# Hybrid encoder layer: adaptive norm, windowed attention, long convolution, gated projection

A Trainium2 kernel in Tile, and a series of changes to it. Each change is traced through the code, then its result is given.

The kernel normalises 128-row tiles of `x`, transposes them on PE, and applies a scale and shift held in `mods`, whose sums `mods_step` forms from `w_ada` partly by matmuls into `ps_s` and partly by VectorE sums in `acc` and `prod`. The result is kept as a high part `hTh` and a low part `hTl`, and `proj` multiplies both by split weights, 24 matmuls per 512-column PSUM tile. Hyena filters are generated and transformed into `h_dram`; `long_conv` then transforms data through `split_product` and multiplies the result by them, with short-lived tiles in `fft`, `hy` and `hy2`. Attention, the remaining gates and the output projection follow in later pools. Tile derives every semaphore from the tile accesses and gives each tag a fixed number of slots, so once the slots are taken a tile's first write waits until an earlier tile of the tag has been released.

## The inputs

The reference program's inputs, by name, type and shape:

~~~text
x: float32 [1, 1024, 1024]
c: float32 [1, 1024]
w_ada: float32 [1, 1024, 3072]
b_ada: float32 [1, 3072]
w_in: float32 [1, 1024, 9216]
b_in: float32 [1, 9216]
conv_w: float32 [1, 3, 1536]
conv_b: float32 [1, 1536]
filt_w1: float32 [1, 33, 64]
filt_b1: float32 [1, 64]
filt_w2: float32 [1, 64, 64]
filt_b2: float32 [1, 64]
filt_w3: float32 [1, 64, 64]
filt_b3: float32 [1, 64]
filt_w4: float32 [1, 64, 2048]
filt_freq: float32 [1, 64]
filt_bias: float32 [1, 2, 512]
w_proj_attn: float32 [1, 512, 1024]
w_proj_hyena: float32 [1, 512, 1024]
w_out: float32 [1, 1024, 1024]
b_out: float32 [1, 1024]
ln_g: float32 [1, 1024]
ln_b: float32 [1, 1024]
~~~

## The kernel

This version passes the check below. Parts that the changes do not touch are left out, as marked.

~~~python
import math
from contextlib import ExitStack
import numpy as np
import concourse.bass as bass
import concourse.tile as tile
from concourse import mybir
from concourse._compat import with_exitstack
F32 = mybir.dt.float32
F32R = mybir.dt.float32r
AF = mybir.ActivationFunctionType
ALU = mybir.AluOpType
PSUM = bass.MemoryType.PSUM
DRAM = bass.MemoryType.DRAM
P = 128
S = 1024
D = 1024
KT = D // P
N_HEADS = 8
HD = 64
NB = 2048
NEG = -8e30
ALPHA = 2.0 ** 0.25
C_Q, C_K, C_V = 0, 1536, 3072
C_GA, C_HY, C_GH, C_RA, C_RH = 4608, 5120, 6656, 7168, 8192
_p = np.arange(P)
B_OF_P = 16 * (_p % 8) + 4 * ((_p // 8) % 4) + _p // 32
N_EARLY = 13
SUB = (0, 0)
SX_BUFS = 3
PE_ROWS = 6
XT = 4
WA = 5
FILLS = (3, 3, 4, 4)
GATES = (0, 1, 2)
PAIRS = 7
V_BUFS = 2
WPRE = (9,9)
POK = ((4,), (2, 5))
LNA = (0, 0, 0, 0, 0, 0, 0, 0)
MLP = (0, 0, 0, 0, 0, 0, 0, 0)
RES = (12, 14, 6, 15, 7, 11, 3)
HIGH = 20000
def _split(t):
    def r12(x):
        m, e = np.frexp(x)
        return np.ldexp(np.round(m * 4096) / 4096, e)
    h = r12(t)
    return h.astype(np.float32), r12(t - h).astype(np.float32)
def _dft_tables():
# ... lines 50 to 53 left out
    con0 = np.zeros((P, 8, P), np.float32)
    for n, j in enumerate(RES):
        m = b[:, None] * j + 16 * b[:, None] * k2[None, :]
        th = 2 * np.pi * (m % NB) / NB
        for i, t in enumerate((np.cos(th), np.sin(th))):
            flt[:, 4 * n + 2 * i], flt[:, 4 * n + 2 * i + 1] = _split(t)
        th = 2 * np.pi * ((m + j * k2[None, :]) % NB) / NB
        for i, t in enumerate((np.cos(th), np.sin(th))):
            con[:, 4 * n + 2 * i], con[:, 4 * n + 2 * i + 1] = _split(t)
    k = np.arange(64)
    alt = np.where(B_OF_P % 2 == 0, 1.0, -1.0)
    for i, k1 in enumerate((0, 8)):
        th = 2 * np.pi * ((b[:, None] * (k1 + 16 * k[None, :])) % NB) / NB
        rows = slice(64 * i, 64 * i + 64)
        c, sn = np.cos(th), -np.sin(th)
        ci, si = 2 * np.cos(th) / NB, -2 * np.sin(th) / NB
        if i == 0:
            sn[:, 0] = alt
            ci[:, 0] = 1 / NB
            si[:, 0] = alt / NB
        for m, (f, v) in enumerate(((c, ci), (sn, si))):
            t = 28 + 4 * m + 2 * i
            flt[:, t, rows], flt[:, t + 1, rows] = _split(f)
# ... lines 77 to 79 left out
def _filter_positions():
    n = 128 * np.arange(16)[:, None] + B_OF_P[None, :]
    t = np.where(n < S, n, NB - n)
    return n, np.where(n == S, 0, t)
# ... lines 84 to 113 left out
def _constants():
    flt, con, con0 = _dft_tables()
    featT, dec = _filter_tables()
    return {
        "t_flt": flt,
        "t_con": con,
        "t_con0": con0,
        "t_feat": featT,
        "t_dec": dec,
        "t_attn": _attn_tables(),
        "t_eye": np.eye(P, dtype=np.float32),
    }
def _a_view(ap):
    return ap.rearrange("p (t r i) -> p t r i", t=8, r=16)
def hybrid_encoder(tc, A, dbg=None):
    ctx = ExitStack()
    with ctx:
        _body(ctx, tc, A, dbg or {})
def _body(ctx, tc, A, dbg):
    nc = tc.nc
    V, ACT, PO, PE, SY = nc.vector, nc.scalar, nc.gpsimd, nc.tensor, nc.sync
    stop = dbg.get("stop")
    HEADS = (slice(0, 64), slice(64, 128))
    cst = ctx.enter_context(tc.tile_pool(name="cst", bufs=1, reuse_waits="tile"))
    dram = ctx.enter_context(tc.tile_pool(name="dram", bufs=1, space=DRAM))
    hctx = ctx.enter_context(ExitStack())
    wraw = ctx.enter_context(tc.tile_pool(name="wraw", bufs=2, reuse_waits="tile"))
    wsp = ctx.enter_context(tc.tile_pool(name="wsp", bufs=2, reuse_waits="tile"))
    hpool = hctx.enter_context(tc.tile_pool(name="hpool", bufs=1, reuse_waits="tile"))
    ps_w = ctx.enter_context(tc.tile_pool(name="ps_w", bufs=3, space=PSUM, reuse_waits="tile"))
    ident = cst.tile([P, P], F32, name="ident")
    SY.dma_start(ident, A["t_eye"])
    cols = cst.tile([P, 152], F32, name="cols")
    epsc = cst.tile([P, 16], F32, name="epsc")
    V.memset(epsc[:, 0:8], 1e-5)
    V.memset(epsc[:, 8:16], -0.5)
    ones = cst.tile([P, 1], F32, name="ones")
    V.memset(ones, 1.0)
    BIN, CW, CB, BADA, CC = 0, 72, 108, 120, 144
    hTh = hpool.tile([P, KT, S], F32R, name="hTh")
    hTl = hpool.tile([P, KT, S], F32R, name="hTl")
    mods = cst.tile([P, 16], F32, name="mods")
    hbias = cst.tile([P, 72], F32, name="hbias")
    h_dram = dram.tile([2, 2, P, 8, 2, 256], F32, name="h_dram")
    h0_dram = dram.tile([2, 2, P, 256], F32, name="h0_dram")
    yh_d = dram.tile([4, P, S], F32, name="yh_d")
    ya_d = dram.tile([4, P, S], F32, name="ya_d")
    r_d = dram.tile([16, P, S], F32, name="r_d")
    stat_d = dram.tile([4, S, 4], F32, name="stat_d")
    wt_d = dram.tile([4, 32, P], F32, name="wt_d")
    gate_d = dram.tile([1, D], F32, name="gate_d")
    x_rows = A["x"][0].rearrange("(i r) d -> r i d", r=16)
    o_rows = A["out"][0].rearrange("(i r) d -> r i d", r=16)
    def nat(ridx):
        return 4 * (ridx % 4) + ridx // 4
    w_in = A["w_in"][0]
    def split_w(src):
        k = src.shape[1]
        wh = wsp.tile([P, KT, P], F32R, name="wh", tag="wh")
        wl = wsp.tile([P, KT, P], F32R, name="wl", tag="wl")
        ACT.copy(wh[:, :k, :], src)
        PO.tensor_tensor(wl[:, :k, :], src, wh[:, :k, :].bitcast(F32), ALU.subtract)
        return wh, wl
    def load_w(src):
        raw = wraw.tile([P, KT, P], F32, name="wr", tag="wr")
        k = src.shape[0] // P
        SY.dma_start(raw[:, :k, :], src.rearrange("(k p) n -> p k n", p=P))
        return raw[:, :k, :]
    ready = {}
    def proj(n0, evac):
        wh, wl = ready.pop(n0, None) or split_w(load_w(w_in[:, n0 : n0 + P]))
        for half in range(2):
            ps = ps_w.tile([P, 512], F32, name="pj", tag="mm")
            sl = slice(512 * half, 512 * half + 512)
            ops = [(w, h, kt) for kt in range(KT) for w, h in ((wh, hTh), (wh, hTl), (wl, hTh))]
            for i, (w, h, kt) in enumerate(ops):
                PE.matmul(ps, w[:, kt, :], h[:, kt, sl], start=i == 0, stop=i == len(ops) - 1)
            evac(half, ps, cols[:, BIN + n0 // P : BIN + n0 // P + 1])
    def silu_tile(n0, sg, th_tile):
        hb = hbias[:, n0 // P : n0 // P + 1]
        def evac(half, ps, bias):
            sl = slice(512 * half, 512 * half + 512)
            th = th_tile()
            ACT.activation(th, ps, AF.Tanh, bias=hb, scale=0.5)
            ACT.activation(sg[:, sl], ps, AF.Identity, bias=hb, scale=0.5)
            V.scalar_tensor_tensor(sg[:, sl], th, 1.0, sg[:, sl], ALU.add, ALU.mult)
        proj(n0, evac)
        return sg
    def gate_r(j, pool):
        n0 = C_RA + P * j
        def evac(half, ps, bias):
            th = pool.tile([P, 512], F32, name="thr", tag="thr", bufs=2)
            ACT.activation(th, ps, AF.Tanh, bias=hbias[:, n0 // P : n0 // P + 1], scale=0.5)
            SY.dma_start(r_d[j][:, 512 * half : 512 * half + 512], th)
        proj(n0, evac)
    with ExitStack() as st:
        fpool = ExitStack()
        fl = fpool.enter_context(tc.tile_pool(name="fl", bufs=1, reuse_waits="tile", side="right"))
        w4p = fpool.enter_context(tc.tile_pool(name="w4p", bufs=1, reuse_waits="tile", side="right"))
        dkp = fpool.enter_context(tc.tile_pool(name="dkp", bufs=2, reuse_waits="tile", side="right"))
        fft = st.enter_context(tc.tile_pool(name="fft", bufs=PAIRS, reuse_waits="tile"))
        ps_z = st.enter_context(tc.tile_pool(name="ps_z", bufs=3, space=PSUM, reuse_waits="tile"))
        ps_x = st.enter_context(tc.tile_pool(name="ps_x", bufs=2, space=PSUM, reuse_waits="tile"))
        W = 256
        R2 = math.sqrt(0.5)
        CO, SI = math.cos(math.pi / 8), math.sin(math.pi / 8)
        TN = SI / CO
        def pair():
            return fft.tile([P, 2, W], F32, name="f", tag="f")
        def new():
            return pair()[:, 0, :]
        sx = ExitStack()
        sp = sx.enter_context(tc.tile_pool(name="st", bufs=1, reuse_waits="tile"))
        spx = sx.enter_context(tc.tile_pool(name="stx", bufs=2, reuse_waits="tile"))
        rows = sp.tile([P, 2, P], F32, name="rows")
# ... lines 229 to 234 left out
        w23 = fl.tile([P, 2, P], F32, name="w23")
        w1 = fl.tile([66, P], F32, name="w1")
        PO.memset(w23, 0.0)
        PO.memset(w1, 0.0)
        hid = [fl.tile([P, 4, 256], F32R, name="hid", tag=f"hid{e}") for e in range(2)]
        fcol = fl.tile([P, 8], F32, name="fcol")
        frow = fl.tile([4, 2, HD], F32, name="frow")
        xT = sp.tile([P, KT, S], F32, name="xT")
        acc = sp.tile([P, D], F32, name="acc")
        ps_s = [ps_z.tile([P, 512], F32, name="ps_s", tag="z") for _ in range(2)]
        prod = sp.tile([P, D], F32, name="prod")
        def mods_step(kt):
            wa = [spx.tile([P, D], F32, name="wa", tag="wa", bufs=WA) for _ in range(2)]
            cc = cols[:, CC + kt : CC + kt + 1]
            for h, dst, k0 in ((0, acc, 0), (1, prod, PE_ROWS)):
                SY.dma_start(wa[h], A["w_ada"][0][P * kt : P * kt + P, D * h : D * h + D])
                if kt == k0:
                    V.tensor_scalar(dst, wa[h], cc, None, ALU.mult)
                elif kt > k0:
                    V.scalar_tensor_tensor(dst, wa[h], cc, dst, ALU.mult, ALU.add)
                else:
                    for q in range(2):
                        PE.matmul(ps_s[q][0:1, :], cc, wa[h][:, 512 * q : 512 * q + 512], start=kt == 0, stop=kt == k0 - 1)
        def load_x(t):
            xt = spx.tile([P, D], F32, name="xt", tag="xt", bufs=XT)
            for e in range(2):
                SY.dma_start(xt[64 * e : 64 * e + 64, :], x_rows[nat(2 * t + e)])
            return xt
        def hidden():
            SY.dma_start(frow[0:1], A["filt_freq"].unsqueeze(1).to_broadcast([1, 2, HD]))
            for l in range(3):
                SY.dma_start(frow[l + 1 : l + 2], A[f"filt_b{l + 1}"].unsqueeze(1).to_broadcast([1, 2, HD]))
            for e, h in enumerate(HEADS):
                SY.dma_start(w1[33 * e : 33 * e + 33, h], A["filt_w1"][0])
                SY.dma_start(w23[h, 0, h], A["filt_w2"][0])
                SY.dma_start(w23[h, 1, h], A["filt_w3"][0])
            px = ps_x.tile([P, 512], F32, name="px", tag="px")
            PE.transpose(px[:, 0:4], frow.rearrange("l e k -> l (e k)"), ident[0:4, 0:4])
            V.tensor_copy(fcol[:, 0:4], px[:, 0:4])
            MAGIC = 1.5 * 2.0 ** 23
            P1 = 6.28125
            P2 = 2 * math.pi - P1
            PI_IN = float(np.nextafter(np.float32(math.pi), np.float32(0)))
            hq = [None, None]
            yield
            for l in range(3):
                for b in range(2):
                    px = ps_x.tile([P, 512], F32, name="px", tag="px")
                    if l == 0:
                        feat = sp.tile([66, 512], F32, name="feat", tag="feat", bufs=2)
                        for e in range(2):
                            SY.dma_start(feat[33 * e : 33 * e + 33], A["t_feat"][:, S * e + 512 * b : S * e + 512 * b + 512])
                        PE.matmul(px, w1, feat, start=True, stop=True)
                    else:
                        PE.matmul(px, w23[:, l - 1, :], hq[b], start=True, stop=True)
                    arg, k = [pair().rearrange("p a w -> p (a w)") for _ in range(2)]
                    V.tensor_scalar(arg, px, fcol[:, l + 1 : l + 2], fcol[:, 0:1], ALU.add, ALU.mult)
# ... lines 292 to 299 left out
            for b in range(2):
                for e in range(2):
                    hi, lo = HEADS[e], HEADS[1 - e]
                    h = lambda r: hid[e][r, 2 * b : 2 * b + 2, :].rearrange("p a w -> p (a w)")
                    ACT.copy(h(hi), hq[b][hi])
                    V.tensor_tensor(h(lo), hq[b][hi], h(hi).bitcast(F32), ALU.subtract)
        mlp = hidden()
        pre = (C_HY, C_HY + P)
        xt = load_x(0)
        for t in range(8):
            nxt = load_x(t + 1) if t < 7 else None
            bst = spx.tile([P, 2, 6], F32, name="bst", tag="bst")
            for e in range(2):
                V.bn_stats(bst[:, e, :], xt[:, 512 * e : 512 * e + 512])
            mv = spx.tile([P, 4], F32, name="mv", tag="mv")
            V.bn_aggr(mv[:, 0:2], bst)
            PO.tensor_tensor(mv[:, 2:3], mv[:, 1:2], epsc[:, 0:1], ALU.add)
            PO.tensor_tensor(mv[:, 3:4], mv[:, 2:3], epsc[:, 8:9], ALU.pow)
            if LNA[t]:
                PO.tensor_scalar(mv[:, 2:3], mv[:, 0:1], mv[:, 3:4], -1.0, ALU.mult, ALU.mult)
                ACT.activation(xt, xt, AF.Identity, scale=mv[:, 3:4], bias=mv[:, 2:3])
            else:
                V.tensor_scalar(xt, xt, mv[:, 0:1], mv[:, 3:4], ALU.subtract, ALU.mult)
            for q in range(2):
                px = ps_x.tile([P, 512], F32, name="px", tag="px")
                for a in range(4):
                    PE.transpose(px[:, a * P : (a + 1) * P], xt[:, (4 * q + a) * P : (4 * q + a + 1) * P], ident)
                ACT.copy(xT[:, 4 * q : 4 * q + 4, t * P : (t + 1) * P], px.rearrange("p (k s) -> p k s", k=4))
            if t == 0:
                px = ps_x.tile([P, 512], F32, name="px", tag="px")
                for i in range(2):
                    PE.transpose(px[:, i * P : (i + 1) * P], rows[:, i, :], ident)
                V.tensor_copy(cols[:, 0:72], px[:, 0:72])
                V.tensor_copy(cols[:, 72:152], px[:, P : P + 80])
                V.tensor_scalar(hbias, cols[:, 0:72], 0.5, None, ALU.mult)
            mods_step(t)
            xt = nxt
            for n0 in pre:
                if WPRE[n0 - C_HY >> 7] == t:
# ... lines 339 to 343 left out
        srow = spx.tile([P, D], F32, name="xt", tag="xt", bufs=XT)[0:1, :]
        for q in range(2):
            ACT.copy(srow[:, 512 * q : 512 * q + 512], ps_s[q][0:1, :])
        ps_m = ps_z.tile([P, 512], F32, name="ps_m", tag="z")
        for n in range(8):
            PE.matmul(ps_m[:, n : n + 1], srow[:, P * n : P * n + P], ones[0:1, :], start=True, stop=True)
        V.tensor_copy(mods, cols[:, BADA : BADA + 16])
        V.tensor_tensor(mods[:, 8:16], ps_m[:, 0:8], mods[:, 8:16], ALU.add)
        part = sp.tile([P, 16, 8], F32, name="part")
        for h, src in enumerate((acc, prod)):
            for q in range(2):
                px = ps_w.tile([P, 512], F32, name="px", tag="mm")
                for a in range(4):
                    n = 4 * q + a
                    PE.transpose(px[:, a * P : (a + 1) * P], src[:, n * P : (n + 1) * P], ident)
                n = 8 * h + 4 * q
                V.tensor_reduce(part[:, n : n + 4, :], px.rearrange("p (a b s) -> p a b s", a=4, b=8),
                                mybir.AxisListType.X, ALU.add)
        psum = sp.tile([P, 16], F32, name="psum")
        V.tensor_reduce(psum, part, mybir.AxisListType.X, ALU.add)
        V.tensor_tensor(mods, mods, psum, ALU.add)
        V.tensor_scalar_add(mods[:, 8:16], mods[:, 8:16], 1.0)
        for half in range(2):
            for kt in range(KT):
                xh, sl = xT[:, kt, 512 * half : 512 * half + 512], slice(512 * half, 512 * half + 512)
                ACT.activation(hTh[:, kt, sl], xh, AF.Identity, scale=mods[:, 8 + kt : 9 + kt], bias=mods[:, kt : kt + 1])
                V.tensor_scalar(xh, xh, mods[:, 8 + kt : 9 + kt], mods[:, kt : kt + 1], ALU.mult, ALU.add)
                (PO if kt in POK[half] else V).tensor_tensor(hTl[:, kt, sl], xh, hTh[:, kt, sl].bitcast(F32), ALU.subtract)
        for _ in mlp:
            pass
        sx.close()
        fl3 = fpool.enter_context(tc.tile_pool(name="fl3", bufs=1, reuse_waits="tile", side="right"))
        tabf = fl3.tile([P, 36, P], F32R, name="tabf")
        PO.dma_start(tabf, A["t_flt"])
        hx = st.enter_context(tc.tile_pool(name="hx", bufs=1, reuse_waits="tile"))
        def tt(a, b, op, out=None):
            o = pair() if out is None else out
            V.tensor_tensor(o, a, b, op)
            return o
        def add(a, b, out=None):
            return tt(a, b, ALU.add, out)
        def sub(a, b, out=None):
            return tt(a, b, ALU.subtract, out)
        def stt(a, s, b, out=None):
            o = pair() if out is None else out
            V.scalar_tensor_tensor(o, a, s, b, ALU.mult, ALU.add)
            return o
        def stage1(u0, u1, e, s, d, q):
            add(u0, u1, s)
            t = add(s[:, 0:2], s[:, 2:4])
            y = pair()
            add(t[:, 0], t[:, 1], y[:, 0])
            sub(t[:, 0], t[:, 1], y[:, 1])
            yield -1, y
            yield 0, sub(s[:, 0:2], s[:, 2:4])
            sub(u0, u1, d)
            m = pair()
            sub(d[:, 1], d[:, 3], m[:, 0])
            add(d[:, 1], d[:, 3], m[:, 1])
            yield 1, stt(m, R2, d[:, 0:3:2])
            yield 2, stt(m, -R2, d[:, 0:3:2])
            m = pair()
            sub(e[:, 2], e[:, 6], m[:, 0])
            add(e[:, 2], e[:, 6], m[:, 1])
            ea, eb = stt(m, R2, e[:, 0:5:4]), stt(m, -R2, e[:, 0:5:4])
            sub(e[:, 1:4:2], e[:, 7:4:-2], q[:, 0:2])
            add(e[:, 1:4:2], e[:, 7:4:-2], q[:, 2:4])
            f = stt(q[:, 1:3], TN, q[:, 0:4:3])
            yield 3, stt(f, CO, ea)
            yield 4, stt(f, -CO, ea)
            f = stt(q[:, 0:4:3], -TN, q[:, 1:3])
            yield 5, stt(f, CO, eb)
            yield 6, stt(f, -CO, eb)
        def split_product(j, y, tab, inverse, pool, eng):
            z = ps_z.tile([P, 2, W], F32, name="z", tag="z")
            yh, yl = [pool.tile([P, 3, W], F32R, name="y" + q, tag="y" + q, bufs=2) for q in "hl"]
            at = int(inverse)
            c, n = slice(at, at + 2), 2 - 2 * at
            ACT.copy(yh[:, c, :], y)
            eng.tensor_tensor(yl[:, c, :], y, yh[:, c, :].bitcast(F32), ALU.subtract)
            if j < 0:
                for i in range(2):
                    ops = []
                    for q in range(2):
                        t = 28 + 4 * i + 2 * q
                        for m, v in ((t, yh), (t, yl), (t + 1, yh)):
                            ops.append((tab[:, m, :], v[:, q, :]))
                    for k, (m, v) in enumerate(ops):
                        PE.matmul(z[:, i, :], m, v, start=k == 0, stop=k == 5)
                return z
            ACT.mul(yh[:, n, :], y[:, at, :], -1.0)
            ACT.mul(yl[:, n, :], yl[:, 2 * at, :].bitcast(F32), -1.0)
            ops = []
            for i, lo in ((0, at), (1, 1 - at)):
                t = 4 * j + 2 * i
                for m, v in ((t, yh), (t, yl), (t + 1, yh)):
                    ops.append((tab[:, m, :], v[:, lo : lo + 2, :]))
            for k, (m, v) in enumerate(ops):
                PE.matmul(z, m, v, start=k == 0, stop=k == 5)
            return z
        def conv_product(j, y, inverse):
            if j >= 0:
                return split_product(j, y, tcon, inverse, hy2, (V, PO)[SUB[int(inverse)]])
            z = ps_z.tile([P, 2, W], F32, name="z", tag="z")
            for i in range(2):
                for q in range(2):
                    t = 4 * int(inverse) + 2 * i + q
                    PE.matmul(z[:, i, :], tcon0[:, t, :], y[:, q, :], start=q == 0, stop=q == 1)
            return z
        def gen_filter(hc, o):
            cs = slice(W * hc, W * hc + W)
            g = fl3.tile([P, 16, W], F32, name="g", tag="g")
            u = fl3.tile([P, 4, W], F32, name="gu", tag="gu")
            w4 = []
            for e in range(2):
                raw = w4p.tile([P, W], F32, name="w4r", tag=f"w4r{e}")
# ... lines 460 to 462 left out
                wh, wl = [w4p.tile([P, W], F32R, name="w4" + q, tag=f"w4{q}{e}") for q in "hl"]
                ACT.copy(wh, raw)
                V.tensor_tensor(wl, raw, wh.bitcast(F32), ALU.subtract)
                w4.append((wh, wl))
            fb = fl.tile([1, W], F32, name="fb", tag="fb")
            SY.dma_start(fb, A["filt_bias"][0][o : o + 1, cs])
            for a in range(0, 8, 2):
                for e in range(2):
                    px = ps_x.tile([P, 2, W], F32, name="px", tag="px")
                    dk = dkp.tile([P, 2, W], F32, name="dk", tag="dk")
                    SY.dma_start(dk, A["t_dec"][:, a + 8 * e : a + 8 * e + 2, cs])
                    wh, wl = w4[e]
                    for m in range(2):
                        hs = hid[e][:, a // 2, P * m : P * m + P]
                        PE.matmul(px[:, m, :], hs, wh, start=True, stop=False)
                        PE.matmul(px[:, m, :], hs[HEADS[e]], wl[HEADS[e]], start=False, stop=True)
                    b = a + 8 * e
                    V.tensor_tensor(g[:, b : b + 2], px, dk, ALU.mult)
# ... lines 481 to 486 left out
            for j, y in stage1(u, g[:, 8:12], g, g[:, 12:16], u, g[:, 8:12]):
                z = split_product(j, y, tabf, False, fl3, V)
                hs = fl3.tile([P, 2, W], F32, name="hs", tag="hs", bufs=2)
                ACT.mul(hs, z, 2.0 / NB if j >= 0 else 1.0)
                if j < 0:
                    h0 = fl.tile([P, W], F32, name="h0", tag="h0")
                    PO.tensor_copy(h0, hs[:, 0, :])
                    PO.tensor_copy(h0[0:1, :], hs[0:1, 1, :])
                    PO.memset(hs[0:1, 1, :], 0.0)
                    SY.dma_start(h0_dram[hc, o], h0)
                SY.dma_start(h_dram[hc, o, :, j + 1], hs)
        def conv_to_rows(ft, dst, co):
            u = hx.tile([P, S], F32, name="u", tag="u")
            y = hx.tile([P, S], F32, name="y", tag="yc")
            uv = _a_view(u)
            def evac(half, ps, bias):
                ACT.activation(uv[:, :, 8 * half : 8 * half + 8, :].rearrange("p t r i -> p r t i"),
                               ps.rearrange("p (r t i) -> p r t i", r=8, t=8), AF.Identity, bias=bias)
            proj(C_HY + P * ft, evac)
            w = [cols[:, CW + 12 * k + ft : CW + 12 * k + ft + 1] for k in range(3)]
            ACT.activation(y, u, AF.Identity, scale=w[1], bias=cols[:, CB + ft : CB + ft + 1])
            u3, y3 = u.rearrange("p (t m) -> p t m", t=8), y.rearrange("p (t m) -> p t m", t=8)
            for a, b, lo, hi, k in (
                (y3[:, :, 0:96], u3[:, :, 32:128], None, None, 2),
                (y3[:, :, 96:120], u3[:, :, 8:32], None, None, 2),
# ... lines 512 to 519 left out
            for q in range(2):
                px = ps_x.tile([P, 512], F32, name="px", tag="px")
                for a in range(4):
                    PE.transpose(px[:, a * P : (a + 1) * P], y[:, (4 * q + a) * P : (4 * q + a + 1) * P], ident)
                ACT.copy(dst[:, 4 * q : 4 * q + 4, co : co + P], px.rearrange("p (a c) -> p a c", a=4))
        def long_conv(x, hc, o):
            quad = lambda tag: hy.tile([P, 4, W], F32, name="q", tag="q" + tag)
            tmp = lambda: hy2.tile([P, 2, W], F32, name="iv", tag="iv", bufs=6)
            vs = {}
            for j, y in stage1(x[:, 0:4], x[:, 4:8], x, quad("s"), quad("d"), quad("q")):
                ht = hy2.tile([P, 2, W], F32, name="ht", tag="ht")
                SY.dma_start(ht, h_dram[hc, o, :, j + 1])
                z = conv_product(j, y, False)
                p1, p2 = pair(), pair()
                V.tensor_tensor(p1, z, ht, ALU.mult)
                if j >= 0:
                    V.tensor_tensor(p2, z, ht[:, ::-1, :], ALU.mult)
                else:
                    h0 = hy.tile([P, W], F32, name="h0", tag="h0")
                    SY.dma_start(h0, h0_dram[hc, o])
                    V.tensor_tensor(p2[:, 0, :], z[:, 0, :], ht[:, 1, :], ALU.mult)
                    V.tensor_tensor(p2[:, 1, :], z[:, 1, :], h0, ALU.mult)
                sub(p1[:, 0, :], p1[:, 1, :], p1[:, 0, :])
                add(p2[:, 0, :], p2[:, 1, :], p1[:, 1, :])
                v = conv_product(j, p1, True)
                if j % 2:
                    zi, v = v, hy2.tile([P, 2, W], F32, name="v", tag="v", bufs=V_BUFS)
                    ACT.copy(v, zi)
                vs[j] = v
                if j == 0:
                    t = tmp()
                    add(vs[-1][:, 0], vs[-1][:, 1], t[:, 0])
                    sub(vs[-1][:, 0], vs[-1][:, 1], t[:, 1])
                    s = quad("t")
                    add(t, v, s[:, 0:2])
                    sub(t, v, s[:, 2:4])
                elif j == 2:
                    d = quad("s")
                    add(vs[1], v, d[:, 0:3:2])
                    m = sub(vs[1], v, tmp())
                    add(m[:, 0], m[:, 1], d[:, 1])
                    sub(m[:, 1], m[:, 0], d[:, 3])
                elif j == 4:
                    ea, fa = add(vs[3], v, tmp()), sub(vs[3], v, tmp())
                elif j == 6:
                    eb, fb = add(vs[5], v, tmp()), sub(vs[5], v, tmp())
            e04, m = add(ea, eb, tmp()), sub(ea, eb, tmp())
            add(e04, s[:, 0:1].to_broadcast([P, 2, W]), e04)
            e26 = tmp()
            add(m[:, 0], m[:, 1], e26[:, 0])
            sub(m[:, 1], m[:, 0], e26[:, 1])
# ... lines 571 to 588 left out
        def conv_x(hc, k, tag="xx"):
            pool, n = (hx, 2) if tag == "xx" else (hy, 1)
            x = pool.tile([P, 8, W], F32, name="xx", tag=tag, bufs=n)
            for c in range(2):
                conv_to_rows(4 * k + 2 * hc + c, x, P * c)
            return x
        def conv_order(x, z, hc, o):
            with tc.high_priority(offset=HIGH):
                for a, y in long_conv(z, hc, o):
                    V.tensor_tensor(x[:, a], y, x[:, a], ALU.mult)
            return x
        def out_gate(z, hc):
            for c in range(2):
                ft = 2 * hc + c
                sg = hx.tile([P, S], F32, name="sg", tag="yc")
                silu_tile(C_GH + P * ft, sg, lambda: hx.tile([P, 512], F32, name="thr", tag="thr", bufs=2))
                yh = hx.tile([P, S], F32, name="yh", tag="u")
                for q in range(2):
                    px = ps_x.tile([P, 512], F32, name="px", tag="px")
# ... lines 608 to 614 left out
        def fill(n):
            for _ in range(n):
                j = next(early, None)
                if j is not None:
                    gate_r(j, hx)
# ... lines 620 to 629 left out
        hy = st.enter_context(tc.tile_pool(name="hy", bufs=1, reuse_waits="tile", side="right"))
        tcon0 = hy.tile([P, 8, P], F32, name="tcon0")
        SY.dma_start(tcon0, A["t_con0"])
        tcon = hy.tile([P, 28, P], F32R, name="tcon")
        PO.dma_start(tcon, A["t_con"])
        hy2 = st.enter_context(tc.tile_pool(name="hy2", bufs=2, reuse_waits="tile", side="right"))
# ... lines 636 to 654 left out
    with ExitStack() as st:
        at = st.enter_context(tc.tile_pool(name="at", bufs=2, reuse_waits="tile"))
        at1 = st.enter_context(tc.tile_pool(name="at1", bufs=1, reuse_waits="tile"))
        ps_s = st.enter_context(tc.tile_pool(name="ps_s", bufs=2, space=PSUM, reuse_waits="tile"))
        ps_p = st.enter_context(tc.tile_pool(name="ps_p", bufs=2, space=PSUM, reuse_waits="tile"))
        ps_o = st.enter_context(tc.tile_pool(name="ps_o", bufs=1, space=PSUM, reuse_waits="tile"))
        tab = at1.tile([P, 1152], F32, name="tab")
        SY.dma_start(tab, A["t_attn"])
        qsc = at1.tile([P, 4], F32, name="qsc")
        qb = at1.tile([P, 3, 4], F32, name="qb")
        for h in range(N_HEADS):
            V.memset(qsc[HEADS[h % 2], h // 2 : h // 2 + 1], 2.0 ** (h + 1))
        V.tensor_tensor(qb, cols[:, 0:12].rearrange("p (g r) -> p g r", g=3),
                        qsc.unsqueeze(1).to_broadcast([P, 3, 4]), ALU.mult)
        def to_a(dst, sc):
            dv = _a_view(dst)
            def evac(half, ps, bias):
                ACT.activation(dv[:, :, 8 * half : 8 * half + 8, :].rearrange("p t r i -> p r t i"),
                               ps.rearrange("p (r t i) -> p r t i", r=8, t=8), AF.Identity, bias=sc[1], scale=sc[0])
            return evac
        def to_pi(dst, sc=None):
            def evac(half, ps, bias):
                ACT.activation(dst[:, 512 * half : 512 * half + 512], ps, AF.Identity, bias=sc[1] if sc else bias,
                               scale=sc[0] if sc else 1.0)
            return evac
        def to_keys(dst):
            dv = dst.rearrange("p (t r i) -> p t r i", t=9, r=16)
            PO.memset(dv[:, 0, :, 0:4], 0.0)
            PO.memset(dv[:, 8, :, 4:8], 0.0)
            def evac(half, ps, bias):
                pv = ps.rearrange("p (r t i) -> p r t i", r=8, t=8)
                rs = slice(8 * half, 8 * half + 8)
                for lo in range(2):
                    ACT.activation(dv[:, lo : lo + 8, rs, 4 - 4 * lo : 8 - 4 * lo].rearrange("p t r i -> p r t i"),
                                   pv[:, :, :, 4 * lo : 4 * lo + 4], AF.Identity, bias=bias)
            return evac
        def values(src, n, tag):
            v = at1.tile([P, n, 4, HD], F32R, name="v", tag=tag)
            for q in range(0, n, 4):
                m = min(4, n - q)
                pp = ps_p.tile([P, 512], F32, name="pp", tag="pp")
                for a in range(m):
                    PE.transpose(pp[:, a * P : (a + 1) * P], src[:, (q + a) * P : (q + a + 1) * P], ident)
                pv = pp[:, : m * P].rearrange("p (a e c) -> p a e c", a=m, e=2)
                hi = v[:, q : q + m, 0:4:3, :]
                ACT.copy(hi, pv)
                V.tensor_tensor(v[:, q : q + m, 1:3, :], pv, hi.bitcast(F32), ALU.subtract)
            return v
        def split(src, dst, lows):
            for e in range(2):
                ACT.copy(dst[e][HEADS[e]], src[HEADS[e]])
                V.tensor_tensor(lows[e], src[HEADS[e]], dst[e][HEADS[e]].bitcast(F32), ALU.subtract)
        def qkv(pr, g):
# ... lines 708 to 710 left out
            tmp = lambda n: at.tile([P, 1152], F32, name="tmp", tag="tmp")[:, :n]
            if g == 2:
                q, k = [at1.tile([P, S], F32, name=x, tag=x) for x in "qk"]
                proj_qkv(pr, g, C_Q + o, to_pi(q, sc))
                proj_qkv(pr, g, C_K + o, to_pi(k))
                def scores(t, b, ss, e):
                    PE.matmul(ss, q[HEADS[e], P * t : P * t + P], k[HEADS[e], b : b + P], start=True, stop=True)
            else:
                qs = [at1.tile([P, S], F32R, name="qs", tag=f"qs{g}{e}") for e in range(2)]
                ks = [at1.tile([P, nk], F32R, name="ks", tag=f"ks{g}{e}") for e in range(2)]
                kl = at1.tile([P, nk], F32R, name="kl", tag=f"kl{g}")
# ... lines 722 to 729 left out
                def scores(t, b, ss, e):
                    h = HEADS[e]
                    PE.matmul(ss, qs[e][:, P * t : P * t + P], ks[e][:, b : b + 256], start=True, stop=False)
                    PE.matmul(ss, qs[e][h, P * t : P * t + P], kl[h, b : b + 256], start=False, stop=True)
# ... lines 734 to 738 left out
        def values_pi(pr):
            v = at1.tile([P, 8, 2, 4, HD], F32R, name="v", tag="v1")
            bv = at1.tile([P, S], F32, name="os", tag="os")[:, 0:256]
# ... lines 742 to 745 left out
            for q in range(2):
                raw = wraw.tile([P, KT, P], F32, name="wr", tag="wr")
# ... lines 748 to 751 left out
            def part(ps, t, q, first, last):
                wh, wl = ws[q]
                ops = [(h, w, k) for k in range(4) for h, w in ((hTh, wh), (hTl, wh), (hTh, wl))]
                for i, (h, w, k) in enumerate(ops):
                    PE.matmul(ps[:, t % 2], h[:, 4 * q + k, P * t : P * t + P], w[:, 2 * k : 2 * k + 2, :],
                              start=first and t % 2 == 0 and i == 0, stop=last and t % 2 == 1 and i == len(ops) - 1)
            for u in (0, 4):
                ps = [ps_w.tile([P, 2, 256], F32, name="pj", tag="mm") for _ in range(2)]
# ... lines 760 to 762 left out
                for i in range(2):
                    t = u + 2 * i
                    vt = at.tile([P, 1152], F32, name="tmp", tag="tmp")[:, :512]
# ... lines 766 to 771 left out
        def softmax_av(h, n, scores, tabs, vals, stat, dst):
# ... lines 773 to 775 left out
            for t in range(8):
                ss = ps_s.tile([P, 512], F32, name="ss", tag="ss")
                scores(t, ss)
                sx = at.tile([P, 384], F32, name="sx", tag="sx", bufs=SX_BUFS)
# ... lines 780 to 783 left out
                pp = ps_p.tile([P, 512], F32, name="pp", tag="pp")
                for a in range(n):
                    PE.transpose(pp[:, a * P : (a + 1) * P], sx[:, a * P : (a + 1) * P], ident)
                pt = at.tile([P, 3, 2, P], F32R, name="pt", tag="pt")
                ACT.copy(pt[:, :n, 0, :], blk(pp))
                V.tensor_tensor(pt[:, :n, 1, :], blk(pp), pt[:, :n, 0, :].bitcast(F32), ALU.subtract)
                if t % 2 == 0:
                    po = ps_o.tile([P, 2, 2, P], F32, name="po", tag="po")
# ... lines 792 to 798 left out
        def ada_gate():
            acc = at1.tile([P, D], F32, name="sg", tag="sg")
            PO.memset(acc, 0.0)
            SY.dma_start(acc[0:1, :], A["b_ada"][0:1, 2048:3072])
            for kt in range(KT):
                wa = wraw.tile([P, KT, P], F32, name="wr", tag="wr").rearrange("p k n -> p (k n)")
# ... lines 805 to 808 left out
            for h in range(2):
                sl = slice(512 * h, 512 * h + 512)
                pg = ps_p.tile([P, 512], F32, name="pg", tag="pp")
                PE.matmul(pg[0:1, :], ones, acc[:, sl], start=True, stop=True)
                grow = at1.tile([P, 512], F32, name="th", tag="th")[0:1, :]
# ... lines 814 to 817 left out
        def proj_qkv(pr, g, n0, evac):
            proj(n0, evac)
            if pr == 1 and g:
                next(gate_steps, None)
        for pr in range(4):
            stat = at.tile([P, 2, 8, 2, 2], F32, name="stat", tag="stat")
            ho = [at1.tile([P, S], F32, name="ho", tag=f"ho{od}") for od in range(2)]
            s1, v1 = qkv(pr, 0)
            for e in range(2):
                def sc(t, ss):
                    s1(t, P * t, ss[:, 0:256], e)
                def tabs(t):
                    if t in (0, 7):
                        return tab[:, 0:512].rearrange("p (b x c) -> p x b c", x=2, c=P)[:, t // 7]
                    return tab[:, 128:384].rearrange("p (b c) -> p b c", c=P)
# ... lines 833 to 837 left out
            sab = at1.tile([P, 8, 2, 2], F32, name="sab", tag="sab")
# ... lines 839 to 844 left out
            sg = at1.tile([P, S], F32, name="sg", tag="sg")
            silu_tile(C_GA + P * pr, sg, lambda: at1.tile([P, 512], F32, name="th", tag="th"))
            for e in range(2):
                def sc(t, ss):
                    o = t % 2 * P
                    s2(t, t // 2 * 256, ss[:, o : o + 256], e)
                    s3(t, P * t, ss[:, 256 - 2 * o : 384 - 2 * o], e)
                def tabs(t):
                    o = 512 + 256 * (t % 2)
                    return tab[:, o : o + 384].rearrange("p (b c) -> p b c", c=P)
                def vals(t):
                    v = [v23[:, t // 2 * 2, 0], v23[:, t // 2 * 2 + 1, 0]]
                    v.insert(0 if t % 2 else 2, v23[:, t, 1])
                    return v
                softmax_av(2 * pr + e, 3, sc, tabs, vals, stat[:, 1], ho[1])
            f = at1.tile([P, 2, 8, 2], F32, name="f", tag="f")
            mm = at1.tile([P, 8, 2], F32, name="mm", tag="mm")
            dd = at1.tile([P, 2, 8, 2], F32, name="dd", tag="dd")
# ... lines 863 to 872 left out
            pp = ps_p.tile([P, 512], F32, name="pp", tag="pp")
            PE.transpose(pp[0:32, 0:P], f.rearrange("p o t e -> p (o t e)"), ident)
            fr = at1.tile([32, P], F32, name="fr", tag="fr")
# ... lines 876 to 878 left out
            for od in (1, 0):
                wt = at1.tile([P, 8, P], F32, name="os", tag="os")
# ... lines 881 to 897 left out
    with ExitStack() as st:
        rg = st.enter_context(tc.tile_pool(name="rg", bufs=2, reuse_waits="tile"))
# ... lines 900 to 902 left out
    with ExitStack() as st:
        oc = st.enter_context(tc.tile_pool(name="oc", bufs=1, reuse_waits="tile"))
        ow = st.enter_context(tc.tile_pool(name="ow", bufs=2, reuse_waits="tile"))
        ps_f = st.enter_context(tc.tile_pool(name="ps_f", bufs=4, space=PSUM, reuse_waits="tile"))
        wo = A["w_out"][0]
        woh = oc.tile([P, KT, D], F32R, name="woh")
        wol = oc.tile([P, KT, D], F32R, name="wol")
        for half in range(2):
            sl = slice(512 * half, 512 * half + 512)
            yy = {}
            for b in (1, 0):
                yh_, yl_ = [ow.tile([P, 4, 512], F32R, name="y" + x, tag=f"y{x}{b}", bufs=1) for x in "hl"]
                for k in range(0, 4, 2):
                    tag = ("rs", "xt")[b] if half == 0 else "wor"
                    yr = ow.tile([P, 2, 512], F32, name="yr", tag=tag)
# ... lines 918 to 923 left out
            for j in range(8):
                js = slice(P * j, P * j + P)
                mt = ow.tile([P, 512], F32, name="mt", tag="mt")
                m2 = ow.tile([P, 512], F32, name="m2", tag="m2")
                raw = wraw.tile([P, KT, P], F32, name="wr", tag="wr")
# ... lines 929 to 931 left out
                for b in (1, 0):
                    th = ow.tile([P, 512], F32, name="thr", tag="thr")
                    SY.dma_start(th, r_d[8 * b + j, :, sl])
                    ps = ps_w.tile([P, 512], F32, name="pj", tag="mm")
# ... lines 936 to 941 left out
                mh, ml_ = [ow.tile([P, 512], F32R, name="m" + x, tag=f"mg{x}", bufs=8) for x in "hl"]
# ... lines 943 to 945 left out
            if half == 0:
                bc = {}
                for name, src in (("gate", gate_d), ("bo", A["b_out"]), ("lng", A["ln_g"]), ("lnb", A["ln_b"])):
                    t = ow.tile([P, D], F32, name="rs", tag="wor") if name == "gate" else oc.tile([P, D], F32, name="b" + name)
# ... lines 950 to 952 left out
                hg = oc.tile([P, D], F32, name="hg")
                V.tensor_scalar(hg, bc["gate"], 0.5, None, ALU.mult)
                for kt in range(KT):
                    wr = ow.tile([P, D], F32, name="wor", tag="wor")
# ... lines 957 to 959 left out
            for q in range(4):
                t = 4 * half + q
                xt = ow.tile([P, D], F32, name="xt", tag="xt")
# ... lines 963 to 965 left out
                rs = ow.tile([P, D], F32, name="rs", tag="rs")
                bst = ow.tile([P, 4, 6], F32, name="bst", tag="bst")
                pieces = (slice(0, 512), slice(512, 1024)) if t < 7 else (slice(0, 512), slice(512, 768), slice(768, 1024))
                for ds_ in pieces:
                    po = ps_f.tile([P, 512], F32, name="po", tag="po")[:, : ds_.stop - ds_.start]
# ... lines 971 to 979 left out
                mv = ow.tile([P, 4], F32, name="mv", tag="mv")
# ... lines 981 to 989 left out
_INS = [
# ... lines 991 to 994 left out
def kernel(**inputs):
# ... lines 996 to 1003 left out
    for name, a in arrays.items():
        aps[name[3:]] = nc.dram_tensor(name, a.shape, mybir.dt.from_np(a.dtype), kind="ExternalInput").ap()
    aps["out"] = nc.dram_tensor("out_x", (1, S, D), F32, kind="ExternalOutput").ap()
# ... lines 1007 to 1011 left out
~~~

## The check

Each version is built for the chip and then run in the instruction-level simulator with its race detector on. The run must end, and the outputs must be finite and agree with the reference within bounds. A version can fail by a data race (a PSUM bank conflict among them), a semaphore race, a deadlock, NaN or inf, wrong values, a read of memory that it has not written, or a refusal by the build. The simulator fills memory that was never written with NaN and refuses most reads of bytes that still belong to an earlier tile. Tile gives a tile its slot at its first write; tiles of one tag take their slots in the order in which the code first writes them, while other ready work may be reordered; a deadlock over slots is found when the kernel is built.

## Change 1, to the kernel above

~~~diff
--- before.py
+++ after.py
@@ -27,13 +27,17 @@
 N_EARLY = 13
 SUB = (0, 0)
 SX_BUFS = 3
-PE_ROWS = 6
+PE_ROWS = (6, 6)
+R2C = 6
 XT = 4
 WA = 5
 FILLS = (3, 3, 4, 4)
 GATES = (0, 1, 2)
 PAIRS = 7
 V_BUFS = 2
+IVB = 4
+YB = 2
+HTB = 2
 WPRE = (9,9)
 POK = ((4,), (2, 5))
 LNA = (0, 0, 0, 0, 0, 0, 0, 0)
@@ -246,15 +250,26 @@
         def mods_step(kt):
             wa = [spx.tile([P, D], F32, name="wa", tag="wa", bufs=WA) for _ in range(2)]
             cc = cols[:, CC + kt : CC + kt + 1]
-            for h, dst, k0 in ((0, acc, 0), (1, prod, PE_ROWS)):
+            for h, dst in enumerate((acc, prod)):
                 SY.dma_start(wa[h], A["w_ada"][0][P * kt : P * kt + P, D * h : D * h + D])
-                if kt == k0:
+                k0 = PE_ROWS[h]
+                if kt < k0:
+                    for q in range(2):
+                        PE.matmul(ps_s[q][64 * h : 64 * h + 1, :], cc, wa[h][:, 512 * q : 512 * q + 512],
+                                  start=kt == 0, stop=kt == k0 - 1)
+                elif kt == k0:
                     V.tensor_scalar(dst, wa[h], cc, None, ALU.mult)
-                elif kt > k0:
+                else:
                     V.scalar_tensor_tensor(dst, wa[h], cc, dst, ALU.mult, ALU.add)
-                else:
-                    for q in range(2):
-                        PE.matmul(ps_s[q][0:1, :], cc, wa[h][:, 512 * q : 512 * q + 512], start=kt == 0, stop=kt == k0 - 1)
+        def rows_to_columns():
+            for h in range(2):
+                hs = slice(64 * h, 64 * h + 1)
+                for q in range(2):
+                    ACT.copy(srow[hs, q], ps_s[q][hs, :])
+                for n in range(8):
+                    PE.matmul(ps_m[:, 8 * h + n : 8 * h + n + 1], srow[hs, n // 4, P * (n % 4) : P * (n % 4) + P], ones[hs],
+                              start=True, stop=True)
+            V.tensor_tensor(mods, ps_m[:, 0:16], cols[:, BADA : BADA + 16], ALU.add)
         def load_x(t):
             xt = spx.tile([P, D], F32, name="xt", tag="xt", bufs=XT)
             for e in range(2):
@@ -281,7 +296,7 @@
                 for b in range(2):
                     px = ps_x.tile([P, 512], F32, name="px", tag="px")
                     if l == 0:
-                        feat = sp.tile([66, 512], F32, name="feat", tag="feat", bufs=2)
+                        feat = sp.tile([P, 2, 512], F32, name="feat", tag="feat")[0:66, 0, :]
                         for e in range(2):
                             SY.dma_start(feat[33 * e : 33 * e + 33], A["t_feat"][:, S * e + 512 * b : S * e + 512 * b + 512])
                         PE.matmul(px, w1, feat, start=True, stop=True)
@@ -334,6 +349,10 @@
                 V.tensor_scalar(hbias, cols[:, 0:72], 0.5, None, ALU.mult)
             mods_step(t)
             xt = nxt
+            if t == R2C:
+                srow = sp.tile([65, 2, 512], F32, name="feat", tag="feat")
+                ps_m = ps_z.tile([P, 512], F32, name="ps_m", tag="z")
+                rows_to_columns()
             for n0 in pre:
                 if WPRE[n0 - C_HY >> 7] == t:
                     ready[n0] = split_w(load_w(w_in[:, n0 : n0 + P]))
@@ -341,14 +360,6 @@
                 next(mlp, None)
         for n0 in pre[len(ready):]:
             ready[n0] = split_w(load_w(w_in[:, n0 : n0 + P]))
-        srow = spx.tile([P, D], F32, name="xt", tag="xt", bufs=XT)[0:1, :]
-        for q in range(2):
-            ACT.copy(srow[:, 512 * q : 512 * q + 512], ps_s[q][0:1, :])
-        ps_m = ps_z.tile([P, 512], F32, name="ps_m", tag="z")
-        for n in range(8):
-            PE.matmul(ps_m[:, n : n + 1], srow[:, P * n : P * n + P], ones[0:1, :], start=True, stop=True)
-        V.tensor_copy(mods, cols[:, BADA : BADA + 16])
-        V.tensor_tensor(mods[:, 8:16], ps_m[:, 0:8], mods[:, 8:16], ALU.add)
         part = sp.tile([P, 16, 8], F32, name="part")
         for h, src in enumerate((acc, prod)):
             for q in range(2):
@@ -416,7 +427,7 @@
             yield 6, stt(f, -CO, eb)
         def split_product(j, y, tab, inverse, pool, eng):
             z = ps_z.tile([P, 2, W], F32, name="z", tag="z")
-            yh, yl = [pool.tile([P, 3, W], F32R, name="y" + q, tag="y" + q, bufs=2) for q in "hl"]
+            yh, yl = [pool.tile([P, 3, W], F32R, name="y" + q, tag="y" + q, bufs=YB) for q in "hl"]
             at = int(inverse)
             c, n = slice(at, at + 2), 2 - 2 * at
             ACT.copy(yh[:, c, :], y)
@@ -524,10 +535,10 @@
                 ACT.copy(dst[:, 4 * q : 4 * q + 4, co : co + P], px.rearrange("p (a c) -> p a c", a=4))
         def long_conv(x, hc, o):
             quad = lambda tag: hy.tile([P, 4, W], F32, name="q", tag="q" + tag)
-            tmp = lambda: hy2.tile([P, 2, W], F32, name="iv", tag="iv", bufs=6)
+            tmp = lambda: hy2.tile([P, 2, W], F32, name="iv", tag="iv", bufs=IVB)
             vs = {}
             for j, y in stage1(x[:, 0:4], x[:, 4:8], x, quad("s"), quad("d"), quad("q")):
-                ht = hy2.tile([P, 2, W], F32, name="ht", tag="ht")
+                ht = hy2.tile([P, 2, W], F32, name="ht", tag="ht", bufs=HTB)
                 SY.dma_start(ht, h_dram[hc, o, :, j + 1])
                 z = conv_product(j, y, False)
                 p1, p2 = pair(), pair()
~~~

The change accumulates the first six `mods_step` rows of both halves in `ps_s`, turns them into columns at `t == R2C` through `srow` on the single `feat` slot, and parameterises several buffer counts. Two things are to be checked: whether `long_conv` can place every `iv` tile in `IVB` slots, and whether the sums at partitions 0 and 64 of `ps_s` are complete and separate when `rows_to_columns` reads them.

`ea`, `fa`, `eb` and `fb` hold the four `iv` slots once `t` and the first `m` have been read. `e04` reads `ea` and `eb`, so it takes a slot that reads of `fa` or `fb` free; those lie past the printed lines, and this place does not carry the verdict. In `ps_s`, `kt` 0 to 5 give each half six matmuls per bank before `R2C = 6`. Partitions 0 and 64 are in different quadrants, and by the Trainium skill's PSUM page a first matmul clears only quadrants it writes. The sums are complete and separate.

`rows_to_columns` breaks on `ps_m`. With `h = 0`, `srow[hs, ...]` and `ones[hs]` sit at partition 0; with `h = 1`, at partition 64. These one-row matmuls use different row tiles, and all sixteen write 128 partitions of one bank. The first `h = 1` matmul needs the `ACT.copy` into its `srow` row, which depends on no `h = 0` matmul. Queue order alone does not separate row tiles: the same page leaves that to software and reports silently wrong sums at one column. The two groups race.

Verdict: it fails with a data race.

Result: the version failed with a data race.

~~~text
PsumBankConflict: PSUM bank conflict (core 0): PE WRITE(ps_m_361) and the earlier PE WRITE(ps_m_361) both use PSUM bank 4, partitions 0-31, and nothing orders them: the earlier instruction is PE instruction #90 and engine PE is only synchronized with PE instructions through #82. PSUM collision: two Tensor Engine matmuls from different row tiles (stationary operands at SBUF partitions 0 and 64, tiling mode 32x128) write the same PSUM bank quadrant (partitions 0-127 and 0-127) without ordering. The PE array runs different row tiles of one tiling mode concurrently; on trn2 this is NRT error 1004 (PSUM_COLLISION) at 4 or more fp32 columns per matmul and silently wrong sums at 1-2 columns. Order the two with a semaphore wait, or put them on different banks. (neuron-cc's scheduler fences such pairs, in a pass concourse does not run; Tile serializes the accesses to each PSUM bank.)
[cut]
~~~

## Change 2, to the kernel above

This one passes the check and is taken as given; later changes start from it.

~~~diff
--- before.py
+++ after.py
@@ -24,16 +24,19 @@
 C_GA, C_HY, C_GH, C_RA, C_RH = 4608, 5120, 6656, 7168, 8192
 _p = np.arange(P)
 B_OF_P = 16 * (_p % 8) + 4 * ((_p // 8) % 4) + _p // 32
-N_EARLY = 13
+N_EARLY = 12
 SUB = (0, 0)
 SX_BUFS = 3
 PE_ROWS = 6
 XT = 4
 WA = 5
-FILLS = (3, 3, 4, 4)
-GATES = (0, 1, 2)
+FILLS = (3, 2, 4, 4)
+GATES = (0, 3, 2)
 PAIRS = 7
-V_BUFS = 2
+V_BUFS = 4
+IVB = 4
+YB = 2
+HTB = 1
 WPRE = (9,9)
 POK = ((4,), (2, 5))
 LNA = (0, 0, 0, 0, 0, 0, 0, 0)
@@ -416,7 +419,7 @@
             yield 6, stt(f, -CO, eb)
         def split_product(j, y, tab, inverse, pool, eng):
             z = ps_z.tile([P, 2, W], F32, name="z", tag="z")
-            yh, yl = [pool.tile([P, 3, W], F32R, name="y" + q, tag="y" + q, bufs=2) for q in "hl"]
+            yh, yl = [pool.tile([P, 3, W], F32R, name="y" + q, tag="y" + q, bufs=YB) for q in "hl"]
             at = int(inverse)
             c, n = slice(at, at + 2), 2 - 2 * at
             ACT.copy(yh[:, c, :], y)
@@ -436,8 +439,10 @@
             ops = []
             for i, lo in ((0, at), (1, 1 - at)):
                 t = 4 * j + 2 * i
-                for m, v in ((t, yh), (t, yl), (t + 1, yh)):
+                for m, v in ((t, yh), (t + 1, yh)):
                     ops.append((tab[:, m, :], v[:, lo : lo + 2, :]))
+            for i, lo in ((0, at), (1, 1 - at)):
+                ops.append((tab[:, 4 * j + 2 * i, :], yl[:, lo : lo + 2, :]))
             for k, (m, v) in enumerate(ops):
                 PE.matmul(z, m, v, start=k == 0, stop=k == 5)
             return z
@@ -524,10 +529,10 @@
                 ACT.copy(dst[:, 4 * q : 4 * q + 4, co : co + P], px.rearrange("p (a c) -> p a c", a=4))
         def long_conv(x, hc, o):
             quad = lambda tag: hy.tile([P, 4, W], F32, name="q", tag="q" + tag)
-            tmp = lambda: hy2.tile([P, 2, W], F32, name="iv", tag="iv", bufs=6)
+            tmp = lambda: hy2.tile([P, 2, W], F32, name="iv", tag="iv", bufs=IVB)
             vs = {}
             for j, y in stage1(x[:, 0:4], x[:, 4:8], x, quad("s"), quad("d"), quad("q")):
-                ht = hy2.tile([P, 2, W], F32, name="ht", tag="ht")
+                ht = hy2.tile([P, 2, W], F32, name="ht", tag="ht", bufs=HTB)
                 SY.dma_start(ht, h_dram[hc, o, :, j + 1])
                 z = conv_product(j, y, False)
                 p1, p2 = pair(), pair()
~~~

## Change 3, on top of change 2

~~~diff
--- before.py
+++ after.py
@@ -284,7 +284,7 @@
                 for b in range(2):
                     px = ps_x.tile([P, 512], F32, name="px", tag="px")
                     if l == 0:
-                        feat = sp.tile([66, 512], F32, name="feat", tag="feat", bufs=2)
+                        feat = sp.tile([P, 2, 512], F32, name="feat", tag="feat")[0:66, 0, :]
                         for e in range(2):
                             SY.dma_start(feat[33 * e : 33 * e + 33], A["t_feat"][:, S * e + 512 * b : S * e + 512 * b + 512])
                         PE.matmul(px, w1, feat, start=True, stop=True)
~~~

The change allocates `feat` as a `[P, 2, 512]` tile, uses only its `[0:66, 0, :]` view, and drops `bufs=2` so that the tag takes the count of pool `sp`. Two things are to be checked: whether the second `feat` can take its slot once the matmul on the first has read it, and whether the two DMAs write every element of the view that the `w1` matmul reads.

`sp` is opened with `bufs=1`, so the tag `feat` now has one slot of 2 x 512 x 4 = 4096 bytes per partition. The version it starts from had two slots of 2048 bytes, so the pool's budget is the same. At `l == 0` the tile of `b = 0` is written by two DMAs and read by `PE.matmul(px, w1, feat, start=True, stop=True)`. That matmul needs `w1`, its own `px` and its own `feat`, all of which come before `b = 1` in the code. The first write of the second `feat` waits for the first tile's release, which that matmul allows; the matmul waits for nothing of `b = 1`. No circle of slots forms.

The view `[0:66, 0, :]` is 66 partitions by 512 columns. The DMA of `e = 0` fills partitions 0-32 and that of `e = 1` partitions 33-65, each from a 512-column slice of `t_feat`. The matmul contracts the 66 rows of `w1` with exactly those rows, all 512 columns. Partitions 66-127 and index 1 of the tile stay unwritten, outside the operand, so no NaN enters `px`.

Verdict: it passes the check.

Result: the version passed the check.

## Change 4, on top of change 2

~~~diff
--- before.py
+++ after.py
@@ -439,10 +439,8 @@
             ops = []
             for i, lo in ((0, at), (1, 1 - at)):
                 t = 4 * j + 2 * i
-                for m, v in ((t, yh), (t + 1, yh)):
+                for m, v in ((t, yh), (t, yl), (t + 1, yh)):
                     ops.append((tab[:, m, :], v[:, lo : lo + 2, :]))
-            for i, lo in ((0, at), (1, 1 - at)):
-                ops.append((tab[:, 4 * j + 2 * i, :], yl[:, lo : lo + 2, :]))
             for k, (m, v) in enumerate(ops):
                 PE.matmul(z, m, v, start=k == 0, stop=k == 5)
             return z
~~~

The change puts the `yl` matmuls of `split_product` back between the two `yh` matmuls of each `i`, in one loop. Two things are to be checked: whether the six `ops` still accumulate the same products over all of `z` with `start` only on the first, and whether every `yl` slice can be written before its earlier matmul without waiting on work queued behind that matmul.

For `j >= 0` each `i` appends `(t, yh)`, `(t, yl)` and `(t + 1, yh)`, with `lo` equal to `at` and then `1 - at`. That gives six entries, the same six table and slice pairs as in the version it starts from. Every matmul writes all of `z`, 2 x 256 fp32 or 2048 bytes, one bank. `start=k == 0` clears the bank's written-bits once and overwrites, the five others add, and `stop=k == 5` closes the group, so only the order of summation differs.

`yl` is now read at `k = 1` and `k = 4`. At `k = 1` the slice is `at : at + 2`, which is `c`, written by `eng.tensor_tensor` from `y` and `yh`. At `k = 4` the slice `1 - at : 3 - at` adds index `n`, written by `ACT.mul` from `yl[:, 2 * at, :]`. Both writers precede the matmuls in the code and read no part of this call's `z`. With `YB = 2`, a new `yl` takes a slot used by an earlier call, whose matmuls come earlier in the code and need nothing of this call. The earlier read therefore waits only on work that can proceed.

Verdict: it passes the check.

Result: the version passed the check.
